# A change to a kernel

A Trainium2 kernel in Tile for eight cores. Each change is traced through the code before it is run; then its result is given, and at the end why.

## The inputs

From the reference program:

~~~python
D_MODEL = 2048
BATCH = 1
SEQ = 256
DEPTH = 1
HEAD_DIM = 128
N_HEADS_FOX = 8
N_HEADS_DIL = 8
D_FOX = N_HEADS_FOX * HEAD_DIM
D_DIL = N_HEADS_DIL * HEAD_DIM
MIX_WIDTH = D_FOX + D_DIL
D_IN_PROJ = 3 * D_FOX + N_HEADS_FOX + 3 * D_DIL
D_FF = 256 * (-(-8 * D_MODEL // (3 * 256)))
PLE_DIM = 256
Q_BLOCK = 128
DILATED_PATTERNS = ((128, 1), (512, 4), (2048, 16))
N_REL_BUCKETS = 32
REL_MAX_DISTANCE = 2048
RMS_EPS = 1e-6
NEG_INF = -1e30
kernel_name = "hybrid_fox_dilated_macaron_block"
_drawn_inputs = setup_float32
def setup_float32(seed: int = 0) -> dict:
    key = jax.random.key(0)
    ks = jax.random.split(key, 24)
    nrm = lambda k, shape, s: jax.random.normal(k, shape, jnp.float32) * s
    gain = lambda k: 1.0 + 0.05 * jax.random.normal(k, (DEPTH, D_MODEL), jnp.float32)
    return {
        "x": nrm(ks[0], (BATCH, SEQ, D_MODEL), 1.0),
        "p": nrm(ks[1], (DEPTH, BATCH, SEQ, PLE_DIM), 1.0),
        "norm_ffn1": gain(ks[2]),
        "ffn1_w_gate": nrm(ks[3], (DEPTH, D_MODEL, D_FF), D_MODEL ** -0.5),
        "ffn1_w_up": nrm(ks[4], (DEPTH, D_MODEL, D_FF), D_MODEL ** -0.5),
        "ffn1_w_down": nrm(ks[5], (DEPTH, D_FF, D_MODEL), D_FF ** -0.5),
        "norm_mix": gain(ks[6]),
        "w_in": nrm(ks[7], (DEPTH, D_MODEL, D_IN_PROJ), D_MODEL ** -0.5),
        "b_f": 2.0 + nrm(ks[8], (DEPTH, N_HEADS_FOX), 0.1),
        "w_o": nrm(ks[9], (DEPTH, MIX_WIDTH, D_MODEL), MIX_WIDTH ** -0.5),
        "norm_ffn2": gain(ks[10]),
        "ffn2_w_gate": nrm(ks[11], (DEPTH, D_MODEL, D_FF), D_MODEL ** -0.5),
        "ffn2_w_up": nrm(ks[12], (DEPTH, D_MODEL, D_FF), D_MODEL ** -0.5),
        "ffn2_w_down": nrm(ks[13], (DEPTH, D_FF, D_MODEL), D_FF ** -0.5),
        "norm_ple": gain(ks[14]),
        "w_ple_gate": nrm(ks[15], (DEPTH, D_MODEL, D_MODEL), D_MODEL ** -0.5),
        "w_ple_proj": nrm(ks[16], (DEPTH, PLE_DIM, D_MODEL), PLE_DIM ** -0.5),
        "rel_table": nrm(ks[17], (N_REL_BUCKETS, N_HEADS_DIL), 0.5),
        "norm_final": 1.0 + 0.05 * jax.random.normal(ks[18], (D_MODEL,), jnp.float32),
    }
def setup_float32(seed=0):
    import zlib
    import numpy as np
    out = dict(_drawn_inputs(seed))
    spreads = {}
    factors = {'norm_ffn1': 2.674,
     'b_f': 24.752,
     'norm_ffn2': 3.314,
     'norm_ple': 52.91,
     'norm_mix': 6.443}
    for name, (base, spread) in spreads.items():
        noise = np.random.default_rng([zlib.crc32(name.encode()), seed]).standard_normal(out[name].shape)
        drawn = base * np.exp(spread * noise) if base else spread * noise
        out[name] = __import__('jax').numpy.asarray(drawn.astype(out[name].dtype))
    for name, factor in factors.items():
        out[name] = (out[name] * factor).astype(out[name].dtype)
    return out
def setup_inputs():
    return {k: jnp.asarray(v).astype(jnp.bfloat16) for k, v in setup_float32(0).items()}
~~~

## The kernel

This version passes the check below. Parts that the changes do not touch are left out, as marked.

~~~python
import math
import numpy as np
import concourse.bass as bass
from concourse import mybir
from concourse.libnrt import PhysicalAddress, get_dma_mask_from_physical, logical_to_physical_core_id
BF = mybir.dt.bfloat16
F32 = mybir.dt.float32
FH = mybir.dt.float16
HS = 1.0 / 16
ALU = mybir.AluOpType
ACTF = mybir.ActivationFunctionType
PE = mybir.EngineType.PE
POOL = mybir.EngineType.Pool
D, S, FF = 2048, 256, 704
# ... lines 15 to 18 left out
def input_shard_spec():
    col = (None, None, CORES)
    row = (None, CORES, None)
    return {
        "ffn1_w_gate": col, "ffn1_w_up": col, "ffn1_w_down": row,
        "ffn2_w_gate": col, "ffn2_w_up": col, "ffn2_w_down": row,
        "w_ple_gate": col, "w_ple_proj": col,
        "norm_mix": (None, CORES), "norm_ffn2": (None, CORES), "norm_ple": (None, CORES),
        "norm_final": (CORES,), "w_o": row,
    }
def _peers(arm):
    me = arm.logical % 8
    base = arm.logical - me
    ps = int(arm) % 128
    out = []
    for r in range(8):
        pd = logical_to_physical_core_id(base + r, arm.node_id_4, trn_type="TRN2")
        assert pd // 8 == ps // 8
        mask = sum(1 << e for e in ENGINES[(ps ^ pd) % 8])
        assert mask & ~get_dma_mask_from_physical(ps, pd) == 0
        out.append((r, PhysicalAddress.from_phys(pd), mask))
    return me, out
def _bucket(d):
    me, nb, mx = 16, 32, 2048
    dd = np.maximum(d, 1).astype(np.float32)
    large = me + (np.log(dd / np.float32(me)) / np.float32(math.log(mx / me)) * np.float32(nb - me)).astype(np.int32)
    large = np.minimum(large, nb - 1)
    return np.where(d < me, d, large)
def kernel(tc, ins, outs):
    nc = tc.nc
    pe, act, dve, pool_e, sp = nc.tensor, nc.scalar, nc.vector, nc.gpsimd, nc.sync
    out = outs[0]
    pid = sp.partition_id()
    u = np.arange(383) - 127
    dist = 128 - u
    oh = np.zeros((2, 32, 384), np.float32)
    for m in range(383):
        if dist[m] >= 0:
            oh[1, _bucket(np.array([dist[m]]))[0], m] = 1.0
    p_i, j_i = np.arange(128)[:, None], np.arange(256)[None, :]
    dd = 128 + p_i - j_i
    cnt = ((dd >= 0) & (dd <= 128)).astype(int) + ((dd >= 0) & (dd % 4 == 0)) + ((dd >= 0) & (dd % 16 == 0))
    lnc = np.where(cnt > 0, np.log(np.maximum(cnt, 1)), -1e30)
    causal = np.where(dd >= 0, 0.0, -1e30)
    k_i, q_i = np.arange(128)[:, None], np.arange(128)[None, :]
    tri = np.concatenate([-(k_i <= q_i).astype(np.float32), -np.ones((128, 128))], axis=1)
    import ml_dtypes
    base_d = nc.inline_tensor(np.stack([causal, lnc]).astype(np.float32), name="cbase")
    tri_d = nc.inline_tensor(np.stack([tri, 0 * tri]).astype(np.float16), name="ctri")
    oh_d = nc.inline_tensor(oh.astype(ml_dtypes.bfloat16), name="conehot")
    id_d = nc.inline_tensor(np.eye(128).astype(ml_dtypes.bfloat16), name="cident")
    from contextlib import ExitStack
# ... lines 71 to 77 stand in the diff
        DR = ctx.enter_context(tc.tile_pool(name="dr", bufs=1, space=bass.MemoryType.DRAM))
        def mm(shape=(128, 512), dt=F32):
            return MM.tile(list(shape), dt, name="mmt", tag="mm")
        def aux(shape=(128, 512), dt=F32):
            return AUX.tile(list(shape), dt, name="auxt", tag="aux")
        kind = pid // 4
        Sync = mybir.DependencyInfo(mybir.DependencyClass.Sync, mybir.DependencyReason.SCHED_ONLY)
        window = []
        def load(o, i, paced=0):
            d = sp.dma_start(out=o, in_=i)
# ... lines 88 to 93 stand in the diff
        xt = [xt2[:, h, :] for h in range(2)]
        load(xt[0], ins["x"][0, 0:128, :])
        g1r = P.tile([16, 128], BF, name="g1r")
        act.dma_start(out=g1r[:], in_=ins["norm_ffn1"][0, :].rearrange("(k p) -> k p", p=128))
        xT2 = P.tile([128, 2, 16, 128], BF, name="xT2", tag="xT")
        xT = [xT2[:, h, :, :] for h in range(2)]
        def gu_tile(n, c):
            wg, wu = ins[f"ffn{n}_w_gate"], ins[f"ffn{n}_w_up"]
            t = WGU.tile([128, 2, 2 * FF], BF, name="wgut", tag="wgu")
            if n == 1 and c == 0:
                for k in range(2):
                    rows = slice(k * 128, (k + 1) * 128)
                    load(t[:, k, 0:FF], wg[0, rows, :])
                    load(t[:, k, FF:2 * FF], wu[0, rows, :])
                return t
            rows = slice(c * 256, (c + 1) * 256)
            load(t[:, :, 0:FF], wg[0, rows, :].rearrange("(k p) f -> p k f", p=128), 2 * (n == 2))
            load(t[:, :, FF:2 * FF], wu[0, rows, :].rearrange("(k p) f -> p k f", p=128), 2 * (n == 2))
            return t
        def down_tiles(n):
# ... lines 114 to 120 stand in the diff
            return dn
        gu1 = [gu_tile(1, 0)]
        load(xt[1], ins["x"][0, 128:256, :])
        gu1 += [gu_tile(1, c) for c in range(1, 8)]
        tcol = P.tile([32, 2], BF, name="tcol")
        bft = P.tile([128, 2], BF, name="bft")
        ohs = P.tile([32, 384], BF, name="ohs")
        hsel = (pid % 4) * 2
        with nc.allow_non_contiguous_dma(reason="two columns"):
            load(tcol[:], ins["rel_table"][:, bass.ds(hsel, 2)])
            load(bft[:], ins["b_f"][0:1, bass.ds(hsel, 2)].to_broadcast([128, 2]))
        load(ohs[:], oh_d[bass.ds(kind, 1), :, :].rearrange("o p f -> (o p) f"))
        base = P.tile([128, 256], F32, name="base")
        load(base[:], base_d[bass.ds(kind, 1), :, :].rearrange("o p f -> (o p) f"))
        tris = P.tile([128, 256], FH, name="tris")
        load(tris[:], tri_d[bass.ds(kind, 1), :, :].rearrange("o p f -> (o p) f"))
        dn1 = down_tiles(1)
        xo = [P.tile([128, 256], BF, name=f"xo{h}") for h in range(2)]
        for h in range(2):
            load(xo[h][:], ins["x"][0, h * 128:(h + 1) * 128, bass.ds(pid * 256, 256)])
        gs = P.tile([128, 3, 2], BF, name="gs")
        for i, nme in enumerate(("norm_mix", "norm_ffn2", "norm_ple")):
            load(gs[:, i, :], ins[nme][0, :].rearrange("(k p) -> p k", p=128))
        win = [P.tile([128, 8, 776], BF, name=f"win{i}") for i in range(2)]
        shift = pid * 256 + kind * 2056
        for i in range(2):
# ... lines 147 to 153 stand in the diff
        idh = P.tile([128, 128], FH, name="idh")
        dve.tensor_copy(idh[:], idb[:])
        id2 = P.tile([128, 128], BF, name="id2")
        dve.tensor_scalar(id2[:], idb[:], 2.0 * HS, None, ALU.mult)
        zeros = P.tile([128, 512], BF, name="zeros")
        dve.memset(zeros[:], 0.0)
# ... lines 160 to 179 stand in the diff
                 for i, t in enumerate(agr_f)]
# ... lines 181 to 208 stand in the diff
                dve.tensor_copy(t[:], ps[:])
                rho[h] = t
            rho, inv, rho_later = {}, {}, {}
            def turn_x(h):
                for q in range(4):
                    ps = mm([128, 512], BF) if h == 0 else aux([128, 512], BF)
                    for k in range(4):
                        kt = q * 4 + k
                        pe.transpose(ps[:, k * 128:(k + 1) * 128], xt2[:, h, kt * 128:(kt + 1) * 128], idb[:])
                    dst, src = xT[h][:, q * 4:q * 4 + 4, :], ps[:].rearrange("p (k t) -> p k t", k=4)
                    if q == 1 and h == 0:
                        dve.tensor_copy(dst, src)
                    else:
                        act.copy(dst, src)
            def warm(n):
                ps = aux()
                for _ in range(n):
                    pe.matmul(ps[:], zeros[:, 0:128], zeros[:], start=True, stop=True)
            def stats_x(h):
                sq = W2.tile([128, D], BF, name="sqx", tag="snd")
# ... lines 229 to 237 stand in the diff
            def gu_alloc():
                return [mm(), mm(), mm()]
            cuts = [(0, 512), (512, 1024), (1024, 1408)]
            def gu_step(bk, src, gu, kt):
                for b, (lo, hi) in zip(bk, cuts):
                    w = gu[kt // 2][:, kt % 2, lo:hi]
                    pe.matmul(b[:, 0:hi - lo], src(kt), w.bitcast(FH) if gu is gu1 else w, start=kt == 0, stop=kt == 15)
            def ffn_act(bk, r):
                s = W2.tile([128, FF], F32, name="silu", tag="silu")
                hh = W2.tile([128, FF], FH, name="hh", tag="hh")
                act.activation(s[:, 0:512], bk[0][:, 0:512], ACTF.Silu, scale=r[:])
                act.activation(s[:, 512:704], bk[1][:, 0:192], ACTF.Silu, scale=r[:])
                rh = W2.tile([128, 1], F32, name="rhs", tag="rhs")
                dve.tensor_scalar(rh[:], r[:], HS, None, ALU.mult)
# ... lines 252 to 260 stand in the diff
                dve.tensor_copy(hT[:, 0:3, :], ps[:, 0:3, :])
# ... lines 262 to 313 stand in the diff
                return src
            def rstd_gathered(s, h):
                ss = P.tile([128, 1], F32, name=f"ss{s}{h}")
                dve.tensor_reduce(ss[:], agr[s, h][:, :, 128],
# ... lines 318 to 327 stand in the diff
            pe.transpose(psg[:], g1r[:], idb[0:16, 0:16])
            g1f = P.tile([128, 16], F32, name="g1f")
            dve.tensor_copy(g1f[:], psg[:])
            turn_x(0)
            bkA, bkB = gu_alloc(), gu_alloc()
            stepA = lambda kt: gu_step(bkA, lambda k: xT[0][:, k, :], gu1, kt)
            stepB = lambda kt: gu_step(bkB, lambda k: xT[1][:, k, :], gu1, kt)
            for kt in range(2):
                scaled(kt)
                stepA(kt)
            turn_x(1)
            for kt in range(2):
                stepB(kt)
            for kt in range(2, 10):
                scaled(kt)
                stepA(kt)
                stepB(kt)
            for kt in range(10, 16):
                scaled(kt)
                stepA(kt)
            stats_x(0)
            hA = ffn_act(bkA, rst[0, 0])
# ... lines 350 to 367 stand in the diff
            load(pt[:], ins["p"][0, 0].rearrange("(h p) f -> p h f", p=128))
# ... lines 369 to 406 stand in the diff
            qT, rt, rpair = {}, {}, {}
            qk_cols = [(0, 256), (128, 384)]
            def vf_alloc():
# ... lines 410 to 422 stand in the diff
                rp = P.tile([128, 2], FH, name=f"rp{h}")
                dve.scalar_tensor_tensor(z[:, 0, :], b[:, 256:258], r[:], bff[:], ALU.mult, ALU.add)
                dve.scalar_tensor_tensor(z[:, 1, :], z[:, 0, :], -1.0, z[:, 0, :], ALU.mult, ALU.min)
                act.activation(z[:, 2, :], z[:, 1, :], ACTF.Exp)
                act.activation(z[:, 2, :], z[:, 2, :], ACTF.Ln, bias=1.0)
                dve.tensor_copy(rp[:, 0:1], r[:])
                dve.tensor_tensor(out=rp[:, 1:2], in0=r[:], in1=rp[:, 0:1], op=ALU.subtract)
                v = P.tile([128, 2, 128], FH, name=f"v{h}")
                act.activation(v[:].rearrange("p a b -> p (a b)"), b[:, 0:256], ACTF.Copy, scale=r[:])
                dve.scalar_tensor_tensor(z[:, 3, :], z[:, 0, :], 0.0, z[:, 2, :], ALU.min, ALU.subtract)
                dve.tensor_copy(hl[:, 0:2], z[:, 3, :])
                dve.tensor_tensor(out=hl[:, 2:4], in0=z[:, 3, :], in1=hl[:, 0:2], op=ALU.subtract)
                lfb[h], vt[h], rpair[h] = hl, v, rp
            def attn_r(h):
                ps = aux([128, 128])
                for i in range(2):
                    pe.matmul(ps[:], rpair[h][:, i:i + 1].to_broadcast([128, 128]), idh[:], start=i == 0, stop=i == 1)
                t = P.tile([128, 128], F32, name=f"rt{h}")
                act.copy(t[:], ps[:])
                rt[h] = t
                qT[h] = P.tile([128, 2, 128], FH, name=f"qT{h}")
            def attn_qk(b, h, hd):
                dve.scalar_tensor_tensor(qT[h][:, hd, :], b[:, 0, :], SCALE, rt[h][:], ALU.mult, ALU.mult)
                dve.tensor_tensor(out=kT[:, hd, h * 128:(h + 1) * 128], in0=b[:, 1, :], in1=rt[h][:], op=ALU.mult)
            def attn_scores(h):
                nk = h + 1
                n = nk * 128
                sps = aux([128, 2, 256])
                for hd in range(2):
                    pe.matmul(sps[:, hd, 0:n], qT[h][:, hd, :], kT[:, hd, 0:n], start=True, stop=False)
                    for b in range(nk):
                        for part in range(2):
                            i = part * 2 + hd
                            pe.matmul(sps[:, hd, b * 128:n], lfb[b][:, i:i + 1].to_broadcast([128, 128]),
                                      tris[:, 0:n - b * 128], start=False, stop=b == nk - 1 and part == 1)
                sm = W2.tile([128, 2, 256], F32, name="sm", tag="silu")
                nm = W2.tile([128, 2], F32, name="nm", tag="nm")
                e = W2.tile([128, 2, 256], FH, name="e", tag="hh")
                den = W2.tile([128, 2], F32, name="den", tag="den")
                rd = W2.tile([128, 2], F32, name="rd", tag="rd")
                en = W2.tile([128, 2, 256], FH, name="en", tag="en")
                for hd in range(2):
                    dve.tensor_tensor(out=sm[:, hd, 0:n], in0=sps[:, hd, 0:n], in1=bias[:, hd, 256 - n:256], op=ALU.add)
                    dve.tensor_reduce(nm[:, hd:hd + 1], sm[:, hd, 0:n], mybir.AxisListType.X, ALU.max, negate=True)
                    act.activation(e[:, hd, 0:n], sm[:, hd, 0:n], ACTF.Exp, bias=nm[:, hd:hd + 1],
                                   accum_out=den[:, hd:hd + 1])
                for hd in range(2):
                    dve.reciprocal(rd[:, hd:hd + 1], den[:, hd:hd + 1])
                    dve.tensor_scalar(en[:, hd, 0:n], e[:, hd, 0:n], rd[:, hd:hd + 1], None, ALU.mult)
                return en
            def attn_pT(h, en):
                nk = h + 1
                ps = aux([128, 4, 128], FH)
                for hd in range(2):
                    for b in range(nk):
                        pe.transpose(ps[:, hd * nk + b, :], en[:, hd, b * 128:(b + 1) * 128], idh[:])
                t = W2.tile([128, 4, 128], FH, name="pT", tag="pT")
                dve.tensor_copy(t[:, 0:nk, :], ps[:, 0:nk, :])
                act.copy(t[:, nk:2 * nk, :], ps[:, nk:2 * nk, :])
                return t
            def attn_pv(h, t):
                nk = h + 1
                ps = aux([128, 2, 128])
                for hd in range(2):
                    for b in range(nk):
                        pe.matmul(ps[:, hd, :], vt[b][:, hd, :], t[:, hd * nk + b, :], start=b == 0, stop=b == nk - 1)
                oT = W2.tile([128, 2, 128], FH, name="oT", tag="oT")
                dve.tensor_copy(oT[:, 0, :], ps[:, 0, :])
# ... lines 491 to 547 stand in the diff
            hA = ffn_act(bkA, rA)
            rB = rstd_gathered(1, 1)
            bkB = gu_alloc()
# ... lines 551 to 572 stand in the diff
                for k in range(2):
                    pe.transpose(ps[:, 2 * h + k, :], pt[:, h, k * 128:(k + 1) * 128], idb[:])
            dve.tensor_copy(pT[:].rearrange("p a b c -> p (a b) c"), ps[:])
            projh = {}
            for h in range(2):
                ps = aux([128, 256])
                for k in range(2):
                    pe.matmul(ps[:], pT[:, h, k, :], wpp[:, k, :], start=k == 0, stop=k == 1)
                projh[h] = P.tile([128, 256], F32, name=f"projh{h}")
                act.mul(projh[h][:], ps[:], 0.5)
            def x3_tokens(h):
                xb = W2.tile([128, 2, 128], BF, name="xb", tag="xb")
                pool_e.tensor_copy(xb[:], xres[2, h][:])
                ps = mm([128, 256])
                for k in range(2):
                    pe.matmul(ps[:, k * 128:(k + 1) * 128], xb[:, k, :], idb[:], start=True, stop=True)
# ... lines 589 to 626 stand in the diff
~~~

## The check

Each version is built for the chip and then run in the instruction-level simulator with its race detector on. The run must end, and the outputs must be finite and agree with the reference within bounds. A version can fail by a data race, a semaphore race, a deadlock, NaN or inf, wrong values, a read of memory that it has not written, or a refusal by the build. The simulator fills memory that was never written with NaN and refuses most reads of bytes that still belong to an earlier tile. Tile gives a tile its slot at its first write; tiles of one tag take their slots in the order in which the code first writes them, while other ready work may be reordered; a deadlock over slots is found when the kernel is built.

## Change 1, to the kernel above

~~~diff
--- before.py
+++ after.py
@@ -71,7 +71,7 @@
     with ExitStack() as ctx:
         P = ctx.enter_context(tc.sbuf_pool(name="persist", bufs=1))
         WGU = ctx.enter_context(tc.sbuf_pool(name="wgu", bufs=8))
-        WD = ctx.enter_context(tc.sbuf_pool(name="wd", bufs=6))
+        WD = ctx.enter_context(tc.sbuf_pool(name="wd", bufs=5))
         W2 = ctx.enter_context(tc.sbuf_pool(name="work", bufs=2))
         MM = ctx.enter_context(tc.psum_pool(name="mm", bufs=6))
         AUX = ctx.enter_context(tc.psum_pool(name="aux", bufs=2))
@@ -88,6 +88,11 @@
             if paced:
                 tc.add_manual_dep(d.ins, window[-paced].ins.name, Sync, reason="leave the DMA engines to the exchanges")
             window.append(d)
+        wd5 = P.tile([128, D], BF, name="wd5")
+        pool_e.memset(wd5[64:128, :], 0.0)
+        hTs = [P.tile([128, 6, 128], FH, name=f"hT{h}") for h in range(2)]
+        for h in range(2):
+            pool_e.memset(hTs[h][64:128, 5, :], 0.0)
         idb = P.tile([128, 128], BF, name="idb")
         act.dma_start(out=idb[:], in_=id_d[:, :])
         xt2 = P.tile([128, 2, D], BF, name="xt2", tag="xw")
@@ -114,7 +119,7 @@
             wdn = ins[f"ffn{n}_w_down"]
             dn = []
             for c in range(6):
-                t = WD.tile([128, D], BF, name="wdt", tag="wd")
+                t = WD.tile([128, D], BF, name="wdt", tag="wd") if c < 5 else wd5
                 n_r = 128 if c < 5 else 64
                 load(t[0:n_r, :], wdn[0, c * 128:c * 128 + n_r, :], 2 * (n == 2))
                 dn.append(t)
@@ -147,7 +152,7 @@
             rows = slice(i * 1024, (i + 1) * 1024)
             for c in range(3):
                 load(win[i][:, :, c * 256:(c + 1) * 256],
-                     ins["w_in"][0, rows, bass.ds(shift + c * 1024, 256)].rearrange("(k p) f -> p k f", p=128), 3)
+                     ins["w_in"][0, rows, bass.ds(shift + c * 1024, 256)].rearrange("(k p) f -> p k f", p=128), 2)
             with nc.allow_non_contiguous_dma(reason="two columns"):
                 load(win[i][:, :, 768:770],
                      ins["w_in"][0, rows, bass.ds(hsel + 3072, 2)].rearrange("(k p) f -> p k f", p=128))
@@ -160,20 +165,26 @@
         ones = P.tile([128, 1], BF, name="ones")
         dve.memset(ones[:], 1.0)
         rst = {}
-        def rstd_of(ss, name):
+        def rstd_of(ss, name, eng=pool_e):
             xh = P.tile([128, 2], F32, name=name + "x")
             r = P.tile([128, 1], F32, name=name)
             dve.tensor_scalar(xh[:, 0:1], ss, 1.0 / D, EPS, ALU.mult, ALU.add)
             I32 = mybir.dt.int32
             dve.tensor_scalar(r[:].bitcast(I32), xh[:, 0:1].bitcast(I32), 1, None, ALU.logical_shift_right)
-            dve.tensor_scalar(xh[:, 1:2], xh[:, 0:1], 0.5, None, ALU.mult)
-            dve.tensor_scalar(r[:].bitcast(I32), r[:].bitcast(I32), -1, 0x5F3759DF - (1 << 31), ALU.mult, ALU.add)
+            pool = eng is pool_e
+            dve.tensor_scalar(xh[:, 1:2], xh[:, 0:1], -0.5 if pool else 0.5, None, ALU.mult)
+            dve.tensor_scalar(r[:].bitcast(I32), r[:].bitcast(I32), -1, 0x5F3759DF - (0 if pool else 1 << 31), ALU.mult, ALU.add)
             for _ in range(3):
-                dve.scalar_tensor_tensor(xh[:, 0:1], r[:], xh[:, 1:2], r[:], ALU.mult, ALU.mult)
-                dve.scalar_tensor_tensor(r[:], xh[:, 0:1], 1.5, r[:], ALU.subtract, ALU.mult)
+                if pool:
+                    eng.tensor_tensor(out=xh[:, 0:1], in0=r[:], in1=r[:], op=ALU.mult)
+                    eng.tensor_scalar(xh[:, 0:1], xh[:, 0:1], xh[:, 1:2], 1.5, ALU.mult, ALU.add)
+                    eng.tensor_tensor(out=r[:], in0=r[:], in1=xh[:, 0:1], op=ALU.mult)
+                else:
+                    eng.scalar_tensor_tensor(xh[:, 0:1], r[:], xh[:, 1:2], r[:], ALU.mult, ALU.mult)
+                    eng.scalar_tensor_tensor(r[:], xh[:, 0:1], 1.5, r[:], ALU.subtract, ALU.mult)
             return r
         ag_sem = {}
-        n_ex = 14
+        n_ex = 64
         a2a_b = [P.tile([128, 8, 256], FH, name=f"a2a{h}") for h in range(2)]
         agr_f = [P.tile([128, 8, 129], F32, name=f"agr{h}") for h in range(4)]
         agr_b = [t[:].rearrange("p r c -> p (r c)").bitcast(FH if i < 2 else BF).rearrange("p (r c) -> p r c", r=8)
@@ -181,28 +192,37 @@
         a2a = {(s, h): a2a_b[h] for s in range(3) for h in range(2)}
         agr = {(s, h): agr_f[h] for s in range(3) for h in range(2)}
         fin = agr_f[2:]
+        for t in fin:
+            pool_e.memset(t[:], 0.0)
         shared = [t[:] for t in a2a_b + agr_f]
         with tc.collective(replica_groups=[list(range(8))], shared_outs=shared, sems=n_ex) as cc, \
-                tc.manual_schedule(engines={PE, mybir.EngineType.Activation, mybir.EngineType.DVE, mybir.EngineType.SP}):
+                tc.manual_schedule(engines={PE, mybir.EngineType.Activation, mybir.EngineType.DVE, mybir.EngineType.SP, POOL}):
             slot = iter(range(n_ex))
-            def exchange(dst, src_of):
-                sem = cc.sems[next(slot)]
+            def exchange(buf, dst_of, src_of, src, to=range(8)):
+                sem, sent = cc.sems[next(slot)], cc.sems[next(slot)]
                 for arm in tc.SwitchCoreId([POOL], n=512):
                     me, peers = _peers(arm)
-                    cc.remote_dma_fused([
-                        bass.RemoteDMATransfer(
-                            dma_engine_mask=m, srcs=[src_of(r)],
-                            dsts=[bass.Dst(dst[:, me, :], rid=pa.rid, pnc=pa.pnc, write_sem=sem.sem)],
-                            alu_op=bass.HOSTGEN_ALU_COPY)
-                        for r, pa, m in peers])
-                cc.wait_inc(sem, 16, acquire=[dst[:]], expected_ns=3300)
+                    out = [bass.RemoteDMATransfer(
+                        dma_engine_mask=m, srcs=[src_of(r)],
+                        dsts=[bass.Dst(dst_of(me), rid=pa.rid, pnc=pa.pnc, write_sem=sem.sem)],
+                        alu_op=bass.HOSTGEN_ALU_COPY) for r, pa, m in peers if r in to]
+                    cc.remote_dma_fused(out, local_sem=sent)
+                    cc.wait_inc(sent, 2 * len(out), acquire_for_writing=[src])
+                    if me in to:
+                        cc.wait_inc(sem, 16, acquire=[buf])
+            def send_partials(s, h, snd, p=None):
+                ps = slice(0, 2) if p is None else slice(p, p + 1)
+                cols = slice(ps.start * 128, ps.stop * 128)
+                dst = a2a_b[h][:].rearrange("p r (b c) -> p r b c", b=2)
+                exchange(a2a_b[h][:, :, cols], lambda me: dst[:, me, ps, :], lambda r: snd[:, ps, r, :], snd[:, ps, :, :])
+            def send_message(buf, msgf, p=None, to=range(8)):
+                ws = slice(0, 129) if p is None else (slice(0, 64), slice(64, 129))[p]
+                exchange(buf[:, :, ws], lambda me: buf[:, me, ws], lambda r: msgf[:, ws], msgf[:, ws], to)
             def rho_of(s, h, r):
                 rb = W2.tile([128, 128], BF, name="rb", tag="rb")
                 dve.tensor_copy(rb[:], r[:].to_broadcast([128, 128]))
-                inv = P.tile([128, 1], F32, name=f"inv{s}{h}")
-                dve.reciprocal(inv[:], rb[:, 0:1])
-                return rb, inv
-            def rho_tile(s, h, rb):
+                inv[h] = P.tile([128, 1], F32, name=f"inv{s}{h}")
+                dve.reciprocal(inv[h][:], rb[:, 0:1])
                 ps = aux([128, 128])
                 pe.matmul(ps[:], rb[:], idb[:], start=True, stop=True)
                 t = P.tile([128, 128], F32, name=f"rho{h}", tag=f"rho{h}")
@@ -229,9 +249,7 @@
                 ss = P.tile([128, 1], F32, name=f"ssx{h}")
                 act.activation(sq[:], xt[h], ACTF.Square, accum_out=ss[:])
                 rst[0, h] = r = rstd_of(ss[:], f"r0{h}")
-                rb, inv[h] = rho_of(0, h, r)
-                turn_rho = lambda: rho_tile(0, h, rb)
-                rho_later[h] = turn_rho
+                rho_later[h] = lambda: rho_of(0, h, r)
             def scaled(kt):
                 w = gu1[kt // 2][:, kt % 2, :]
                 dve.tensor_scalar(w.bitcast(FH), w, g1f[:, kt:kt + 1], None, ALU.mult)
@@ -252,9 +270,9 @@
                 dve.scalar_tensor_tensor(hh[:, 0:320], bk[1][:, 192:512], rh[:], s[:, 0:320], ALU.mult, ALU.mult)
                 dve.scalar_tensor_tensor(hh[:, 320:704], bk[2][:, 0:384], rh[:], s[:, 320:704], ALU.mult, ALU.mult)
                 return hh
-            def h_transpose(hh):
+            def h_transpose(hh, h):
                 ps = aux([128, 6, 128], FH)
-                hT = W2.tile([128, 6, 128], FH, name="hT", tag="hT")
+                hT = hTs[h]
                 for k in range(6):
                     n_r = 128 if k < 5 else 64
                     pe.transpose(ps[0:n_r, k, :], hh[:, k * 128:k * 128 + n_r], idh[:])
@@ -262,52 +280,56 @@
                 act.copy(hT[:, 3:5, :], ps[:, 3:5, :])
                 act.copy(hT[0:64, 5, :], ps[0:64, 5, :])
                 return hT
-            def proj_step(n, nk, lhs, rhs, snd):
+            def proj_step(n, nk, lhs, rhs, snd, fast=False):
                 b = mm()
                 for k in range(nk):
-                    pe.matmul(b[:], lhs(k), rhs(k, n), start=k == 0, stop=k == nk - 1)
-                dst = snd[:, 2 * n:2 * n + 2, :].rearrange("p a b -> p (a b)")
-                if n % 2:
+                    w = rhs(k).rearrange("p (r b c) -> p r b c", r=8, b=2)
+                    pe.matmul(b[:].rearrange("p (r c) -> p r c", r=4), lhs(k), w[:, 4 * (n % 2):4 * (n % 2) + 4, n // 2, :],
+                              start=k == 0, stop=k == nk - 1)
+                dst = snd[:, n // 2, 4 * (n % 2):4 * (n % 2) + 4, :].rearrange("p a b -> p (a b)")
+                if fast:
+                    dve.tensor_copy(dst[:, 0:256], b[:, 0:256])
+                    act.copy(dst[:, 256:512], b[:, 256:512])
+                elif n % 2:
                     act.copy(dst, b[:])
                 else:
                     dve.tensor_copy(dst, b[:])
-            def down_steps(hT, dn, snd):
-                def kk(k):
-                    return 128 if k < 5 else 64
-                return [lambda n=n: proj_step(n, 6, lambda k: hT[0:kk(k), k, :],
-                                              lambda k, n: dn[k][0:kk(k), n * 512:(n + 1) * 512], snd) for n in range(4)]
+            def down_steps(hT, dn, snd, fast=False):
+                return [lambda n=n: proj_step(n, 6, lambda k: hT[:, k, :], lambda k: dn[k][:], snd, fast) for n in range(4)]
             def new_send():
-                return W2.tile([128, 8, 256], FH, name="snd", tag="snd")
+                return W2.tile([128, 2, 8, 128], FH, name="snd", tag="snd")
             xres = {}
-            def reduce_and_gather(s, h):
-                rc = a2a[s, h]
-                ps = aux([128, 2, 128])
-                for kt in range(2):
-                    if s == 0:
-                        pe.matmul(ps[:, kt, :], xo[h][:, kt * 128:(kt + 1) * 128], id2[:], start=True, stop=False)
-                    for r in range(8):
-                        pe.matmul(ps[:, kt, :], rc[:, r, kt * 128:(kt + 1) * 128], idh[:],
-                                  start=s != 0 and r == 0, stop=r == 7)
-                xr = P.tile([128, 2, 128], F32, name=f"xr{s}{h}")
-                msgf = W2.tile([128, 129], F32, name="msg", tag="msg")
-                msg = msgf[:].bitcast(FH)
-                sq = W2.tile([128, 2, 128], BF, name="sq", tag="sq")
+            msgs, sqs = {}, {}
+            def reduce_piece(s, h, p, send=True):
+                if p == 0:
+                    xres[s, h] = P.tile([128, 2, 128], F32, name=f"xr{s}{h}")
+                    msgs[h] = W2.tile([128, 129], F32, name="msg", tag="msg")
+                    sqs[h] = W2.tile([128, 2, 128], BF, name="sq", tag="sq")
+                xr, msgf, sq = xres[s, h], msgs[h], sqs[h]
+                cols = slice(p * 128, (p + 1) * 128)
+                ps = aux([128, 128])
                 if s == 0:
-                    act.mul(xr[:], ps[:], 0.5 / HS)
+                    pe.matmul(ps[:], xo[h][:, cols], id2[:], start=True, stop=False)
+                for r in range(8):
+                    pe.matmul(ps[:], a2a_b[h][:, r, cols], idh[:], start=s != 0 and r == 0, stop=r == 7)
+                if s == 0:
+                    act.mul(xr[:, p, :], ps[:], 0.5 / HS)
                 elif s == 1:
-                    dve.tensor_tensor(out=xr[:], in0=ps[:], in1=xres[s - 1, h][:], op=ALU.add)
+                    dve.tensor_tensor(out=xr[:, p, :], in0=ps[:], in1=xres[s - 1, h][:, p, :], op=ALU.add)
                 else:
-                    dve.scalar_tensor_tensor(xr[:], ps[:], 0.5 / HS, xres[s - 1, h][:], ALU.mult, ALU.add)
-                xres[s, h] = xr
-                act.activation(sq[:], xr[:], ACTF.Square)
-                for kt in range(2):
-                    dve.scalar_tensor_tensor(msg[:, kt * 128:(kt + 1) * 128], xr[:, kt, :], gsf[:, s, kt:kt + 1], rho[h][:],
-                                             ALU.mult, ALU.mult)
-                p2 = aux([128, 1])
-                for kt in range(2):
-                    pe.matmul(p2[:], sq[:, kt, :], ones[:], start=kt == 0, stop=kt == 1)
-                dve.tensor_copy(msgf[:, 128:129], p2[:])
-                exchange(agr[s, h], lambda r: msgf[:])
+                    dve.scalar_tensor_tensor(xr[:, p, :], ps[:], 0.5 / HS, xres[s - 1, h][:, p, :], ALU.mult, ALU.add)
+                act.activation(sq[:, p, :], xr[:, p, :], ACTF.Square)
+                dve.scalar_tensor_tensor(msgf[:].bitcast(FH)[:, cols], xr[:, p, :], gsf[:, s, p:p + 1], rho[h][:],
+                                         ALU.mult, ALU.mult)
+                if p == 1:
+                    p2 = aux([128, 1])
+                    for k in range(2):
+                        pe.matmul(p2[:], sq[:, k, :], ones[:], start=k == 0, stop=k == 1)
+                    dve.tensor_copy(msgf[:, 128:129], p2[:])
+                if send:
+                    send_message(agr_f[h], msgf, p)
+                elif p == 1:
+                    send_message(agr_f[h], msgf)
             def gathered(s, h):
                 def src(kt):
                     return agr_b[h][:, kt // 2, (kt % 2) * 128:(kt % 2 + 1) * 128]
@@ -318,10 +340,8 @@
                                   mybir.AxisListType.X, ALU.add)
                 r = rstd_of(ss[:], f"r{s + 1}{h}")
                 e = P.tile([128, 1], F32, name=f"re{s + 1}{h}")
-                dve.tensor_tensor(out=e[:], in0=r[:], in1=inv[h][:], op=ALU.mult)
-                if s < 2:
-                    rb, inv[h] = rho_of(s + 1, h, r)
-                    rho_later[h] = lambda: rho_tile(s + 1, h, rb)
+                pool_e.tensor_tensor(out=e[:], in0=r[:], in1=inv[h][:], op=ALU.mult)
+                rho_later[h] = lambda: rho_of(s + 1, h, r)
                 return e
             warm(10)
             psg = aux([128, 16], BF)
@@ -350,18 +370,18 @@
             stats_x(1)
             for kt in range(10, 14):
                 stepB(kt)
-            hTA = h_transpose(hA)
+            hTA = h_transpose(hA, 0)
             for kt in range(14, 16):
                 stepB(kt)
             wo = P.tile([128, 2, D], BF, name="wo", tag="xT")
             for k in range(2):
-                load(wo[:, k, :], ins["w_o"][0, k * 128:(k + 1) * 128, :], 3)
+                load(wo[:, k, :], ins["w_o"][0, k * 128:(k + 1) * 128, :], 2)
             gu2 = [gu_tile(2, c) for c in range(8)]
             dn2 = down_tiles(2)
             wpg = P.tile([128, 16, 256], BF, name="wpg", tag="xw")
             for i in range(2):
                 load(wpg[:, i * 8:(i + 1) * 8, :],
-                     ins["w_ple_gate"][0, i * 1024:(i + 1) * 1024, :].rearrange("(k p) f -> p k f", p=128), 3)
+                     ins["w_ple_gate"][0, i * 1024:(i + 1) * 1024, :].rearrange("(k p) f -> p k f", p=128), 2)
             wpp = P.tile([128, 2, 256], BF, name="wpp")
             load(wpp[:], ins["w_ple_proj"][0].rearrange("(k p) f -> p k f", p=128))
             pt = P.tile([128, 2, 256], BF, name="pt")
@@ -369,38 +389,47 @@
             gf = P.tile([128, 256], BF, name="gf")
             load(gf[:], ins["norm_final"][None, :].to_broadcast([128, 256]))
             hB = ffn_act(bkB, rst[0, 1])
-            sA = new_send()
-            dA = down_steps(hTA, dn1, sA)
-            dA[0]()
-            rho_later[0]()
-            rho_later[1]()
+            tbs = []
+            for hd in range(2):
+                tb = P.tile([32, 128], BF, name=f"tb{hd}")
+                dve.tensor_copy(tb[:], tcol[:, hd:hd + 1].to_broadcast([32, 128]))
+                tbs.append(tb)
             gsf = P.tile([128, 3, 2], F32, name="gsf")
             dve.tensor_copy(gsf[:], gs[:])
             bff = P.tile([128, 2], F32, name="bff")
             dve.tensor_copy(bff[:], bft[:])
+            sA = new_send()
+            dA = down_steps(hTA, dn1, sA)
+            dA[0]()
+            dA[1]()
+            send_partials(0, 0, sA, 0)
+            dA[2]()
+            rho_later[0]()
             vrep = W2.tile([128, 2, 383], BF, name="vrep", tag="silu")
             scr = DR.tile([128 * 766 + 512], BF, name="scr")
             for hd in range(2):
-                tb = P.tile([32, 128], BF, name=f"tb{hd}")
-                dve.tensor_copy(tb[:], tcol[:, hd:hd + 1].to_broadcast([32, 128]))
                 pv = aux([128, 384])
-                pe.matmul(pv[:], tb[:], ohs[:], start=True, stop=True)
+                pe.matmul(pv[:], tbs[hd][:], ohs[:], start=True, stop=True)
                 act.copy(vrep[:, hd, :], pv[:, 0:383])
+            dA[3]()
+            send_partials(0, 0, sA, 1)
+            hTB = h_transpose(hB, 1)
+            sB = new_send()
+            dB = down_steps(hTB, dn1, sB)
+            dB[0]()
             pool_e.dma_start(out=scr[0:128 * 766].rearrange("(p f) -> p f", f=766), in_=vrep[:].rearrange("p a b -> p (a b)"))
+            rho_later[1]()
+            dB[1]()
+            send_partials(0, 1, sB, 0)
+            reduce_piece(0, 0, 0)
+            dB[2]()
+            reduce_piece(0, 0, 1)
             toep = W2.tile([128, 2, 256], BF, name="toep", tag="sm2")
             for hd in range(2):
                 o = hd * 383 + 127
                 pool_e.dma_start(out=toep[:, hd, :], in_=scr[o:o + 128 * 765].rearrange("(p f) -> p f", f=765)[:, 0:256])
-            for st in dA[1:]:
-                st()
-            exchange(a2a[0, 0], lambda r: sA[:, r, :])
-            hTB = h_transpose(hB)
-            sB = new_send()
-            dB = down_steps(hTB, dn1, sB)
-            dB[0](); dB[1](); dB[2]()
-            reduce_and_gather(0, 0)
             dB[3]()
-            exchange(a2a[0, 1], lambda r: sB[:, r, :])
+            send_partials(0, 1, sB, 1)
             vt, lfb = {}, {}
             bias = P.tile([128, 2, 256], F32, name="bias")
             kT = P.tile([128, 2, 256], FH, name="kT")
@@ -410,13 +439,12 @@
                 return mm([128, 258])
             def vf_step(b, src, kt):
                 pe.matmul(b[:], src(kt), win[kt // 8][:, kt % 8, 512:770], start=kt == 0, stop=kt == 15)
-            def qk_head(src, hd):
-                b = mm([128, 2, 128])
-                for i in range(2):
-                    c = qk_cols[hd][i]
-                    for kt in range(16):
-                        pe.matmul(b[:, i, :], win[kt // 8][:, kt % 8, c:c + 128], src(kt), start=kt == 0, stop=kt == 15)
-                return b
+            def qk_alloc():
+                return mm([128, 2, 128])
+            def qk_part(b, src, hd, i):
+                c = qk_cols[hd][i]
+                for kt in range(16):
+                    pe.matmul(b[:, i, :], win[kt // 8][:, kt % 8, c:c + 128], src(kt), start=kt == 0, stop=kt == 15)
             def attn_lf(b, h, r):
                 z = P.tile([128, 4, 2], F32, name=f"z{h}")
                 hl = P.tile([128, 4], FH, name=f"hl{h}")
@@ -491,57 +519,67 @@
                 act.copy(oT[:, 1, :], ps[:, 1, :])
                 return oT
             def wo_steps(oT, snd):
-                return [lambda n=n: proj_step(n, 2, lambda k: oT[:, k, :], lambda k, n: wo[:, k, n * 512:(n + 1) * 512], snd)
-                        for n in range(4)]
-            rA = rstd_gathered(0, 0)
+                return [lambda n=n: proj_step(n, 2, lambda k: oT[:, k, :], lambda k: wo[:, k, :], snd) for n in range(4)]
             for hd in range(2):
                 dve.tensor_tensor(out=bias[:, hd, :], in0=toep[:, hd, :], in1=base[:], op=ALU.add)
+            reduce_piece(0, 1, 0)
+            rA = rstd_gathered(0, 0)
             srcA, srcB = gathered(0, 0), gathered(0, 1)
             vfA = vf_alloc()
-            for kt in range(16):
-                vf_step(vfA, srcA, kt)
+            for i in range(16):
+                vf_step(vfA, srcA, i)
+            qkA0 = qk_alloc()
+            qk_part(qkA0, srcA, 0, 0)
             attn_lf(vfA, 0, rA)
-            qkA0 = qk_head(srcA, 0)
+            reduce_piece(0, 1, 1)
+            qk_part(qkA0, srcA, 0, 1)
             attn_r(0)
             attn_qk(qkA0, 0, 0)
-            reduce_and_gather(0, 1)
-            qkA1 = qk_head(srcA, 1)
+            qkA1 = qk_alloc()
+            qk_part(qkA1, srcA, 1, 0)
+            qk_part(qkA1, srcA, 1, 1)
             attn_qk(qkA1, 0, 1)
+            rB = rstd_gathered(0, 1)
             vfB = vf_alloc()
-            for kt in range(6):
-                vf_step(vfB, srcB, kt)
+            for i in range(6):
+                vf_step(vfB, srcB, i)
             enA = attn_scores(0)
-            rB = rstd_gathered(0, 1)
-            for kt in range(6, 16):
-                vf_step(vfB, srcB, kt)
+            for i in range(6, 16):
+                vf_step(vfB, srcB, i)
+            pTA = attn_pT(0, enA)
+            qkB0 = qk_alloc()
+            qk_part(qkB0, srcB, 0, 0)
+            oTA = attn_pv(0, pTA)
+            qk_part(qkB0, srcB, 0, 1)
             rho_later[0]()
-            pTA = attn_pT(0, enA)
-            qkB0 = qk_head(srcB, 0)
-            oTA = attn_pv(0, pTA)
             attn_lf(vfB, 1, rB)
             sA = new_send()
             for st in wo_steps(oTA, sA):
                 st()
-            exchange(a2a[1, 0], lambda r: sA[:, r, :])
+            send_partials(1, 0, sA)
             attn_r(1)
             attn_qk(qkB0, 1, 0)
-            qkB1 = qk_head(srcB, 1)
+            qkB1 = qk_alloc()
+            qk_part(qkB1, srcB, 1, 0)
+            qk_part(qkB1, srcB, 1, 1)
             attn_qk(qkB1, 1, 1)
             enB = attn_scores(1)
             rho_later[1]()
-            reduce_and_gather(1, 0)
+            reduce_piece(1, 0, 0)
+            reduce_piece(1, 0, 1)
             pTB = attn_pT(1, enB)
             oTB = attn_pv(1, pTB)
             sB = new_send()
             for st in wo_steps(oTB, sB):
                 st()
-            exchange(a2a[1, 1], lambda r: sB[:, r, :])
+            send_partials(1, 1, sB)
             rA = rstd_gathered(1, 0)
             bkA = gu_alloc()
             srcA = gathered(1, 0)
             for kt in range(8):
                 gu_step(bkA, srcA, gu2, kt)
-            reduce_and_gather(1, 1)
+            reduce_piece(1, 1, 0, send=False)
+            reduce_piece(1, 1, 1, send=False)
             for kt in range(8, 16):
                 gu_step(bkA, srcA, gu2, kt)
             rho_later[0]()
@@ -551,22 +589,29 @@
             srcB = gathered(1, 1)
             for kt in range(6):
                 gu_step(bkB, srcB, gu2, kt)
-            hTA = h_transpose(hA)
+            hTA = h_transpose(hA, 0)
             for kt in range(6, 16):
                 gu_step(bkB, srcB, gu2, kt)
             rho_later[1]()
             hB = ffn_act(bkB, rB)
             sA = new_send()
-            for st in down_steps(hTA, dn2, sA):
-                st()
-            exchange(a2a[2, 0], lambda r: sA[:, r, :])
-            hTB = h_transpose(hB)
+            dA = down_steps(hTA, dn2, sA)
+            dA[0]()
+            dA[1]()
+            dA[2]()
+            hTB = h_transpose(hB, 1)
+            dA[3]()
+            send_partials(2, 0, sA)
             sB = new_send()
-            dB = down_steps(hTB, dn2, sB)
-            dB[0](); dB[1](); dB[2]()
-            reduce_and_gather(2, 0)
+            dB = down_steps(hTB, dn2, sB, True)
+            dB[0]()
+            dB[1]()
+            send_partials(2, 1, sB, 0)
+            dB[2]()
+            reduce_piece(2, 0, 0, send=False)
+            reduce_piece(2, 0, 1, send=False)
             dB[3]()
-            exchange(a2a[2, 1], lambda r: sB[:, r, :])
+            send_partials(2, 1, sB, 1)
             pT = P.tile([128, 2, 2, 128], BF, name="ppT")
             ps = aux([128, 4, 128], BF)
             for h in range(2):
@@ -589,38 +634,42 @@
                 x3 = W2.tile([128, 256], F32, name="x3", tag="x3")
                 dve.tensor_copy(x3[:], ps[:])
                 return x3
-            def ple(h, x3):
-                r = rstd_gathered(2, h)
+            def ple_mm(h, order):
+                src = gathered(2, h)
+                ps = mm([128, 256])
+                for i, kt in enumerate(order):
+                    pe.matmul(ps[:], src(kt), wpg[:, kt, :], start=i == 0, stop=i == 15)
+                return ps
+            def ple_out(h, ps, x3, r):
                 rh = P.tile([128, 1], F32, name=f"rh{h}")
                 dve.tensor_scalar(rh[:], r[:], 0.5, None, ALU.mult)
-                src = gathered(2, h)
-                ps = mm([128, 256])
-                for kt in range(16):
-                    pe.matmul(ps[:], src(kt), wpg[:, kt, :], start=kt == 0, stop=kt == 15)
                 t = W2.tile([128, 256], F32, name="tnh", tag="silu")
                 act.activation(t[:], ps[:], ACTF.Tanh, scale=rh[:])
                 dve.scalar_tensor_tensor(t[:], t[:], 1.0, projh[h][:], ALU.add, ALU.mult)
                 dve.tensor_tensor(out=t[:], in0=t[:], in1=x3[:], op=ALU.add)
                 msgf = W2.tile([128, 129], F32, name="fmsg", tag="msg")
-                msg = msgf[:].bitcast(BF)
                 sq = W2.tile([128, 256], BF, name="fsq", tag="fsq")
                 act.activation(sq[:], t[:], ACTF.Square, accum_out=msgf[:, 128:129])
-                dve.tensor_tensor(out=msg[:, 0:256], in0=t[:], in1=gf[:], op=ALU.mult)
-                exchange(fin[h], lambda r_: msgf[:])
+                dve.tensor_tensor(out=msgf[:].bitcast(BF)[:, 0:256], in0=t[:], in1=gf[:], op=ALU.mult)
+                send_message(fin[h], msgf, to=[0])
             def finish(h):
                 ss = P.tile([128, 1], F32, name=f"ssf{h}")
-                dve.tensor_reduce(ss[:], fin[h][:, :, 128],
-                                  mybir.AxisListType.X, ALU.add)
-                r = rstd_of(ss[:], f"rf{h}")
+                dve.tensor_reduce(ss[:], fin[h][:, :, 128], mybir.AxisListType.X, ALU.add)
+                r = rstd_of(ss[:], f"rf{h}", dve if h else pool_e)
                 o = W2.tile([128, 8, 256], BF, name="o", tag="snd")
-                dve.tensor_scalar(o[:, 0:4, :], agr_b[2 + h][:, 0:4, 0:256], r[:], None, ALU.mult)
-                sp.dma_start(out=out[0, h * 128:(h + 1) * 128, 0:1024], in_=o[:, 0:4, :].rearrange("p a b -> p (a b)"))
-                act.activation(o[:, 4:8, :], agr_b[2 + h][:, 4:8, 0:256], ACTF.Copy, scale=r[:])
-                act.dma_start(out=out[0, h * 128:(h + 1) * 128, 1024:2048], in_=o[:, 4:8, :].rearrange("p a b -> p (a b)"))
+                dve.tensor_scalar(o[:, 0:5, :], agr_b[2 + h][:, 0:5, 0:256], r[:], None, ALU.mult)
+                sp.dma_start(out=out[0, h * 128:(h + 1) * 128, 0:1280], in_=o[:, 0:5, :].rearrange("p a b -> p (a b)"))
+                act.activation(o[:, 5:8, :], agr_b[2 + h][:, 5:8, 0:256], ACTF.Copy, scale=r[:])
+                act.dma_start(out=out[0, h * 128:(h + 1) * 128, 1280:2048], in_=o[:, 5:8, :].rearrange("p a b -> p (a b)"))
+            reduce_piece(2, 1, 0)
+            reduce_piece(2, 1, 1)
             x3A = x3_tokens(0)
-            ple(0, x3A)
-            reduce_and_gather(2, 1)
+            rA = rstd_gathered(2, 0)
+            zA = ple_mm(0, range(16))
+            ple_out(0, zA, x3A, rA)
             x3B = x3_tokens(1)
+            rB = rstd_gathered(2, 1)
+            zB = ple_mm(1, [*range(0, 16, 2), *range(1, 16, 2)])
+            ple_out(1, zB, x3B, rB)
             finish(0)
-            ple(1, x3B)
             finish(1)
~~~

### Trace

1. Hunks in order.
- Pools: `WD` goes from `bufs=6` to `bufs=5`.
- Before `idb`: new persistent `wd5` ([128, 2048] BF, 4 KiB per partition) and `hTs` (two [128, 6, 128] FH tiles), with Pool memsets on partitions 64:128.
- `down_tiles`: chunk 5 is `wd5` for both `n`, instead of a new tile of tag `wd`.
- `win`, `wo` and `wpg` loads: pacing 3 becomes 2.
- `rstd_of`: Newton steps move to Pool by default; `n_ex` becomes 64.
- Exchanges: two semaphores each (`sem`, `sent`), parts of buffers, a `to` list; `fin` is memset; Pool joins `manual_schedule`.
- `rho_of` and `rho_tile` are merged; `stats_x` defers the whole of it.
- `h_transpose` writes `hTs[h]`; `proj_step` reads permuted weight columns; `down_steps` uses all 128 partitions for `k` = 5; `snd` becomes [128, 2, 8, 128].
- `reduce_piece` works in halves; the main sequence is reordered; `ple` is split; `fin` goes to core 0 only; `finish` splits 5/3.

2. Space. `WD` loses one slot of 2048 x 2 = 4096 bytes and `wd5` adds 4096. Tag `hT` in `W2` had two slots of 6 x 128 x 2 = 1536 bytes; `hTs` adds two of the same size. `snd` stays at 2 x 8 x 128 x 2 = 4096 bytes. No growth remains. No refusal for space follows.

3. Does the 128-row contraction for `k` = 5 read unwritten bytes? `pool_e.memset(wd5[64:128, :], 0.0)` and `pool_e.memset(hTs[h][64:128, 5, :], 0.0)` write the upper half. The loads write `t[0:64]`, and `act.copy(hT[0:64, 5, :], ...)` writes the lower half of `hT`. All 128 partitions have a writer, and the zeros survive both uses. This closes.

4. Which tile does each `dn` list hold? `down_tiles(1)` takes five `wd` tiles, filling all 5 slots, and appends `wd5`. `down_tiles(2)` takes five new `wd` tiles, c = 0..4, and appends the same `wd5`. Previously `dn2[5]` was a separate tile that only reused a slot, so its load waited for the release of `dn1[5]`. A release depends on all accessors of the old tile, later ones included. `wd5` is one tile with no release between its uses, so only the order of accesses in the code orders them.

5. In what order does the code access `wd5`? First comes the memset, then `dn1 = down_tiles(1)`, which loads `ffn1_w_down` rows 640:704. Then, after `hTA = h_transpose(hA, 0)`, stand the `wo` loads, `gu2` and `dn2 = down_tiles(2)`, which loads `ffn2_w_down` rows 640:704. Only later come `dA = down_steps(hTA, dn1, sA)` and `dA[0]()`. The lambda `rhs(k)` = `dn[k][:]` gives `wd5[:]` for `k` = 5. So the last writer of `wd5` before that matmul, as traced, is the FFN2 load. The matmul gets a read-after-write dependency on it. On values alone this would multiply FFN1's last 64 hidden rows by FFN2's weights.

6. Can that FFN2 load run before `dA[0]`? The call is `load(t[0:n_r, :], ..., 2 * (n == 2))`, so `paced` is 2. At c = 5 the end of `window` is `dn2[3]`, `dn2[4]`, so `window[-2]` is the load of `dn2[3]`. The manual Sync dependency makes the `wd5` load wait for it. SP is also in `manual_schedule`, so the `wd5` load stands behind `dn2[0]` to `dn2[4]` on the SP queue.

7. When can `dn2[0]` and `dn2[3]` load? All five `wd` slots are held by `dn1[0]` to `dn1[4]`. Each of these is read by matmul `k` = 0..4 of every step `dA[0]` to `dA[3]` and `dB[0]` to `dB[3]`. The first release therefore comes only in `dB[3]`, with the matmul of its `k`. In the first step, `dA[0]`, the PE order is `k` = 0, 1, 2, 3, 4, 5. At `k` = 5 it waits for the FFN2 load of `wd5`. PE is in the manual schedule too, so `dA[1]` to `dB[3]` stand behind that matmul.

8. The cycle: `dA[0]` with `k` = 5 needs the FFN2 load of `wd5`. That load needs the load of `dn2[3]`, which needs a free `wd` slot. The slot needs the matmuls of `dB[3]`, which stand behind `dA[0]` with `k` = 5 on PE. With six slots as before, `dA[0]` at `k` = 5 depended only on the FFN1 load, so `dn2` simply waited. Even with a sixth slot kept, only `dn2[0]` would go through; `dn2[3]` would remain stuck. The cycle does not depend on timing or on other cores.

9. Do the exchange semaphores run out? `send_partials` is called 4 times for s = 0, 2 for s = 1 and 3 for s = 2, giving 9. Messages from `reduce_piece` are 4 for s = 0, 3 for s = 1 and 3 for s = 2, giving 10. `fin` adds 2. That is 21 exchanges and 42 semaphores, within 64. The Trainium skill's overview gives 256 per core. Each semaphore belongs to one exchange, so increments of different exchanges do not meet one wait. This closes.

10. Is the sender's buffer safe? `cc.wait_inc(sent, 2 * len(out), acquire_for_writing=[src])` waits before `src` is rewritten. The number of increments per transfer depends on the masks in `ENGINES`, which is left out, so that count is not judged here.

11. Are the new Pool operands legal? In `rstd_of` Pool touches `r` and `xh`, in `rstd_gathered` also `e` and `inv`, all SBUF tiles; the Trainium skill's GPSIMD page bars only PSUM for this engine. The arithmetic: `xh[:, 1:2]` is -0.5x, then r times (1.5 - 0.5 x r²), with a positive seed. The DVE path keeps a seed with flipped sign and `subtract`, so the sign flips at each of three steps and ends positive. This closes.

12. Is the new `snd` layout consistent? For n = 3, `n // 2` = 1 and `n % 2` = 1: weight columns of ranks 4..7, half 1, 4 x 128 = 512 fp32, one bank. The destination is `snd[:, 1, 4:8, :]`, and `send_partials` sends `snd[:, ps, r, :]` to `dst[:, me, ps, :]`. Ranks and halves match.

13. Do cores other than 0 read unwritten `fin`? `for t in fin: pool_e.memset(t[:], 0.0)` writes it before `finish`. The sum 0 gives rsqrt of EPS, finite. This closes.

14. Weighing. The shared `wd5` is the one fault found. It would give wrong values if the loads could run, but the slot wait and the pacing dependency close a cycle first, on every schedule. The wait on slots is part of that cycle, so the scheduler is expected to meet it when the kernel is built. The forecast is a deadlock, with wrong values second.

Verdict before the run: it deadlocks (chance of passing: 3 in 100).

### Result

The version was refused by the build.

~~~text
AssertionError: expected contiguous dims after the partition dim: ap=[[2048, 128], [1024, 2], [1, 128]]
~~~

## Trying a fix

The message wants contiguous dims after the partition dim. Its 2048 is the row of `snd` (2 x 8 x 128), 1024 (8 x 128) the step between halves, 2 the halves and 128 the run. That is `snd[:, ps, r, :]` with `p=None`, first reached at `send_partials(1, 0, sA)`; `send_partials(1, 1, sB)` and `send_partials(2, 0, sA)` repeat it. The new `[128, 2, 8, 128]` layout set it off. Each source must be one run, so `send_partials` sends the halves separately, curing all three calls. Also mended is the fault of steps 4 to 8: the FFN2 load of `wd5` is traced before FFN1's matmuls. It moves behind `dB[3]()`, keeping one tile, its zero rows and the five slots.

~~~diff
--- before.py
+++ after.py
@@ -122,5 +122,6 @@
                 t = WD.tile([128, D], BF, name="wdt", tag="wd") if c < 5 else wd5
                 n_r = 128 if c < 5 else 64
-                load(t[0:n_r, :], wdn[0, c * 128:c * 128 + n_r, :], 2 * (n == 2))
+                if c < 5 or n == 1:
+                    load(t[0:n_r, :], wdn[0, c * 128:c * 128 + n_r, :], 2 * (n == 2))
                 dn.append(t)
             return dn
@@ -212,5 +213,8 @@
                         cc.wait_inc(sem, 16, acquire=[buf])
             def send_partials(s, h, snd, p=None):
-                ps = slice(0, 2) if p is None else slice(p, p + 1)
+                if p is None:
+                    send_partials(s, h, snd, 0)
+                    p = 1
+                ps = slice(p, p + 1)
                 cols = slice(ps.start * 128, ps.stop * 128)
                 dst = a2a_b[h][:].rearrange("p r (b c) -> p r b c", b=2)
@@ -431,4 +435,5 @@
             dB[3]()
             send_partials(0, 1, sB, 1)
+            load(wd5[0:64, :], ins["ffn2_w_down"][0, 640:704, :], 2)
             vt, lfb = {}, {}
             bias = P.tile([128, 2, 256], F32, name="bias")
~~~

Single halves have one run of 128 and were already accepted for s = 0. Three more exchanges make 24, or 48 semaphores of 64. FFN1's matmuls now read FFN1's rows of `wd5`, and the later load waits for them without holding up any load they need. No space is added. The risk left is a remote race or a semaphore race that the refusal hid, since the parts of the exchanges had never been simulated. Chance of passing: 66 in 100.

The patched version passed the check.

The pass confirms that one run per source is accepted and that both patched faults together are gone; neither hunk was tested alone, the cycle was not seen to fire, and no chip ran it. The patch cures both. It gives up the single transfer of both halves in three calls, and the early queue place of the last FFN2 down load. A rank-major `snd`, or a second `wd5` at 4 KiB more per partition, were other places to mend.

## Why change 1 failed

For `cc.remote_dma_fused` as this kernel calls it, the build takes an SBUF source only if everything after the partition dim is one contiguous run. The rule comes from the refusal itself and from the pass once each source is a single half. Before the change, `sA[:, r, :]` sent one rank's 256 adjacent columns.

The second fault rests on another rule: a read of a tile gets the last write that stands before it in the code. Before the change, FFN2's last chunk was a tile of its own with tag `wd`, so its load waited for the old tile's release and could not come between FFN1's load and FFN1's matmuls.

On a chip. The build refuses this version, so no program exists and nothing reaches a chip.

The trace in hindsight. Step 12 went wrong. It compared ranks and halves between source and destination, which do match, and took that match as enough, without forming the strides for `p=None`, where `ps` spans both halves. Both layouts are printed.

Steps 4 to 8 describe a fault that the code bears out. No run showed it by itself: the operand check stopped the first build, and the patched version moves the load behind `dB[3]()`. Step 14 called the shared `wd5` the one fault found, which it was, but the forecast and verdict of a deadlock were not what the build reported. The count of step 9, 21 exchanges and 42 semaphores, stands for the failing version.

To carry over. When a change reorders the dims of an SBUF buffer that `cc.remote_dma_fused` sends as here, write the source pattern as [step, count] for every call variant, the full-width default included, and check that everything after the partition dim is one contiguous run.
